# Reordering and pinning of the output-projection tail, second norm and first gate/up products

A Trainium2 kernel in Tile, reviewed for correctness before it was run.

## The reference

~~~python
import jax, jax.numpy as jnp
from jax import lax
import numpy as np
D_MODEL = 1024
BATCH = 1
SEQ = 1024
DEPTH = 1
GRID_W = 64
NA_WIDTH = D_MODEL // 2
NA_HEADS = 8
NA_HEAD_DIM = NA_WIDTH // NA_HEADS
WIN_ROWS_MAX = 8
WIN_COLS = 16
POOL_WIDTH = D_MODEL - NA_WIDTH
POOL_WINDOWS = (2, 4, 8, 16)
POOL_GROUPS = len(POOL_WINDOWS)
POOL_GROUP_DIM = POOL_WIDTH // POOL_GROUPS
MIX_WIDTH = NA_WIDTH + POOL_WIDTH
IN_WIDTH = 3 * NA_WIDTH + POOL_WIDTH
D_FF = -(-8 * D_MODEL // (3 * 256)) * 256
EPS = 1e-6
kernel_name = "hybrid_neighbourhood_attn_multiscale_pool_block"
def rms_norm(x, g):
    xf = x.astype(jnp.float32)
    y = xf * lax.rsqrt(jnp.mean(xf * xf, axis=-1, keepdims=True) + EPS)
    return (y * g.astype(jnp.float32)).astype(x.dtype)
def neighbourhood_attention(q, k, v, rpb):
    B, T, H, Dh = q.shape
    rows = T // GRID_W
    wr = min(WIN_ROWS_MAX, rows)
    q = q.reshape(B, rows, GRID_W, H, Dh)
    k = k.reshape(B, rows, GRID_W, H, Dh)
    v = v.reshape(B, rows, GRID_W, H, Dh)
    row_start = jnp.clip(jnp.arange(rows) - wr // 2, 0, rows - wr)
    cols = jnp.arange(GRID_W)
    col_idx = jnp.clip(cols - WIN_COLS // 2, 0, GRID_W - WIN_COLS)[:, None] + jnp.arange(WIN_COLS)
    col_rel = col_idx - cols[:, None] + (WIN_COLS - 1)
    rpb_cols = rpb.astype(jnp.float32)[:, :, col_rel]
    scale = Dh ** -0.5
    def one_row(r):
        rs = row_start[r]
        kb = lax.dynamic_slice_in_dim(k, rs, wr, axis=1)
        vb = lax.dynamic_slice_in_dim(v, rs, wr, axis=1)
        kg = kb[:, :, col_idx]
        vg = vb[:, :, col_idx]
        qr = lax.dynamic_index_in_dim(q, r, axis=1, keepdims=False)
        row_rel = rs + jnp.arange(wr) - r + (WIN_ROWS_MAX - 1)
        bias = jnp.transpose(rpb_cols[:, row_rel], (0, 2, 1, 3))
        s = jnp.einsum('bqhd,bwqkhd->bhqwk', qr, kg,
                       preferred_element_type=jnp.float32) * scale + bias[None]
        p = jax.nn.softmax(s.reshape(B, H, GRID_W, wr * WIN_COLS), axis=-1)
        p = p.reshape(B, H, GRID_W, wr, WIN_COLS).astype(v.dtype)
        return jnp.einsum('bhqwk,bwqkhd->bqhd', p, vg)
    out = lax.map(one_row, jnp.arange(rows))
    return jnp.moveaxis(out, 0, 1).reshape(B, T, H * Dh)
def multiscale_pool(u, w_pool, pool_scale):
    B, T, C = u.shape
    uf = u.astype(jnp.float32)
    csum = jnp.concatenate([jnp.zeros((B, 1, C), jnp.float32), jnp.cumsum(uf, axis=1)], axis=1)
    t = jnp.arange(T)
    outs = []
    for g, w in enumerate(POOL_WINDOWS):
        sl = slice(g * POOL_GROUP_DIM, (g + 1) * POOL_GROUP_DIM)
        lo = jnp.clip(t - w // 2, 0, T)
        hi = jnp.clip(t + w // 2, 0, T)
        cg = csum[:, :, sl]
        mean = (cg[:, hi] - cg[:, lo]) / (hi - lo).astype(jnp.float32)[:, None]
        outs.append(mean - uf[:, :, sl])
    d = jnp.stack(outs, axis=2).astype(u.dtype)
    y = jnp.einsum('btgc,gcd->btgd', d, w_pool).reshape(B, T, C)
    return y * pool_scale
def setup_inputs(seed: int = 0) -> dict:
    key = jax.random.key(seed)
    ks = jax.random.split(key, 14)
    f32 = jnp.float32
    nrm = lambda k, shape, fan_in: jax.random.normal(k, shape, f32) * fan_in ** -0.5
    gain = lambda k, shape: 1.0 + 0.02 * jax.random.normal(k, shape, f32)
    return {
        "x": jax.random.normal(ks[0], (BATCH, SEQ, D_MODEL), f32),
        "norm1_g": gain(ks[1], (DEPTH, D_MODEL)),
        "w_in": nrm(ks[2], (DEPTH, D_MODEL, IN_WIDTH), D_MODEL),
        "q_norm_g": gain(ks[3], (DEPTH, NA_HEAD_DIM)),
        "k_norm_g": gain(ks[4], (DEPTH, NA_HEAD_DIM)),
        "rpb": 0.1 * jax.random.normal(ks[5], (DEPTH, NA_HEADS, 2 * WIN_ROWS_MAX - 1, 2 * WIN_COLS - 1), f32),
        "w_pool": nrm(ks[6], (DEPTH, POOL_GROUPS, POOL_GROUP_DIM, POOL_GROUP_DIM), POOL_GROUP_DIM),
        "pool_scale": gain(ks[7], (DEPTH, POOL_WIDTH)),
        "w_out": nrm(ks[8], (DEPTH, MIX_WIDTH, D_MODEL), MIX_WIDTH),
        "norm2_g": gain(ks[9], (DEPTH, D_MODEL)),
        "w_gate": nrm(ks[10], (DEPTH, D_MODEL, D_FF), D_MODEL),
        "w_up": nrm(ks[11], (DEPTH, D_MODEL, D_FF), D_MODEL),
        "w_down": nrm(ks[12], (DEPTH, D_FF, D_MODEL), D_FF),
    }
def reference(x, norm1_g, w_in, q_norm_g, k_norm_g, rpb, w_pool, pool_scale, w_out,
              norm2_g, w_gate, w_up, w_down):
    B, T, _ = x.shape
    for l in range(DEPTH):
        h = rms_norm(x, norm1_g[l])
        proj = h @ w_in[l]
        q = proj[..., :NA_WIDTH].reshape(B, T, NA_HEADS, NA_HEAD_DIM)
        k = proj[..., NA_WIDTH:2 * NA_WIDTH].reshape(B, T, NA_HEADS, NA_HEAD_DIM)
        v = proj[..., 2 * NA_WIDTH:3 * NA_WIDTH].reshape(B, T, NA_HEADS, NA_HEAD_DIM)
        u = proj[..., 3 * NA_WIDTH:]
        q = rms_norm(q, q_norm_g[l])
        k = rms_norm(k, k_norm_g[l])
        a = neighbourhood_attention(q, k, v, rpb[l])
        p = multiscale_pool(u, w_pool[l], pool_scale[l])
        x = x + jnp.concatenate([a, p], axis=-1) @ w_out[l]
        h2 = rms_norm(x, norm2_g[l])
        x = x + (jax.nn.silu(h2 @ w_gate[l]) * (h2 @ w_up[l])) @ w_down[l]
    return x
_drawn_inputs = setup_inputs
def setup_inputs(seed=0):
    import zlib
    import numpy as np
    out = dict(_drawn_inputs(seed))
    spreads = {}
    factors = {'norm1_g': 4.401,
     'q_norm_g': 8.0,
     'k_norm_g': 8.0,
     'rpb': 17.868,
     'pool_scale': 4.978,
     'norm2_g': 12.57}
    for name, (base, spread) in spreads.items():
        noise = np.random.default_rng([zlib.crc32(name.encode()), seed]).standard_normal(out[name].shape)
        drawn = base * np.exp(spread * noise) if base else spread * noise
        out[name] = __import__('jax').numpy.asarray(drawn.astype(out[name].dtype))
    for name, factor in factors.items():
        out[name] = (out[name] * factor).astype(out[name].dtype)
    return out
~~~

## The kernel before

This version passed the check below.

Parts that the change does not touch are left out, as marked.

~~~python
from contextlib import ExitStack
from functools import partial
import concourse.bass as bass
import concourse.tile as tile
from concourse import mybir
from concourse._compat import with_exitstack
from concourse.masks import make_identity
F32 = mybir.dt.float32
F32R = mybir.dt.float32r
AF = mybir.ActivationFunctionType
ALU = mybir.AluOpType
AX = mybir.AxisListType
PSUM = bass.MemoryType.PSUM
P = 128
DM = 1024
T = 1024
KC = DM // P
NT = T // P
NPAIR = 4
HD = 64
DFF = 2816
NFC = DFF // P
EPS = 1e-6
NEG = -1.0e30
BIG = 3.0e38
CG0 = [0, 1, 3, 4]
COLPAT = [0, 1, 1, 2]
RQ = [[0, 1], [0, 1, 2], [1, 2, 3], [2, 3]]
KE = 2
W0 = 42
WARM = 17
CYC = [3, 3, 3, 4, 4, 4, 4, 4, 4, 4, 4, 5, 5, 5, 4, 4]
R0 = 22
FIRST = [3, 3, 4, 4, 4, 4, 4, 4, 4, 4, 4]
CYC3 = CYC
WCYC = [1, 4, 4, 1, 1] + [2] * 6 + [3]
POOL_W = [2, 4, 8, 16]
DGROUPS = [3, 4, 4]
NPF = NFC // 2
EARLY = 4
RING = 10
SLOTS = 45
LEADP = 3
@with_exitstack
def hybrid_block(ctx, tc, xT, xt, w1, wu, rpbx, wpool, wout, wgu, wd, sm, out):
    nc = tc.nc
    cp = ctx.enter_context(tc.tile_pool(name="cp", bufs=1))
    dp = ctx.enter_context(tc.tile_pool(name="dp", bufs=1, space=bass.MemoryType.DRAM))
    yd = [dp.tile([2, P, T], F32, name=f"yd_{g}") for g in range(4)]
    sp = ctx.enter_context(tc.tile_pool(name="sp", bufs=SLOTS))
    tq_ = ExitStack()
    tq = tq_.enter_context(tc.tile_pool(name="tq", bufs=3))
    mmp = ctx.enter_context(tc.tile_pool(name="mmp", bufs=3, space=PSUM))
    stp = ctx.enter_context(tc.tile_pool(name="stp", bufs=4, space=PSUM))
    pop = ctx.enter_context(tc.tile_pool(name="pop", bufs=1, space=PSUM))
    def slot(dt, name, shape=None):
        return sp.tile(shape or [P, 1024], dt, tag="t4", name=name)
    def touch(a):
        nc.gpsimd.memset(a.bitcast(F32)[:, 0:1], 0.0)
    def bank(pool, name):
        return pool.tile([P, 512], F32, tag="b", name=name)
    sm_sb = cp.tile([P, 22], F32, name="sm_sb")
    g1_sb, psc_sb, gqk, g2_sb = sm_sb[:, 0:8], sm_sb[:, 8:12], sm_sb[:, 12:14], sm_sb[:, 14:22]
    qscale = cp.tile([P, 1], F32, name="qscale")
    ident = cp.tile([P, P], F32, name="ident")
    make_identity(nc, ident)
    vx = cp.tile([P, NT], F32, name="vx")
    evx = cp.tile([P, NT], F32, name="evx")
    rstd = cp.tile([P, NT], F32, name="rstd")
    pin = pin_act = pin_dve = pin_pool = False
    def mm(*a, **k):
        i = nc.tensor.matmul(*a, **k)
# ... lines 73 to 78 left out
    def rsqrt(pool, y, v, n, nm):
        a = pool.tile([P, max(n, 16)], F32, name=f"rsq_{nm}", tag=f"rsq{n}")[:, :n]
        keep(nc.scalar.activation(a, v, AF.Ln))
        keep(nc.scalar.activation(y, a, AF.Exp, scale=-0.5))
        keepd(nc.vector.tensor_tensor(out=a, in0=y, in1=y, op=ALU.mult))
        keepd(nc.vector.scalar_tensor_tensor(out=a, in0=a, scalar=-0.5, in1=v, op0=ALU.mult, op1=ALU.mult))
        keepd(nc.vector.scalar_tensor_tensor(out=y, in0=a, scalar=1.5, in1=y, op0=ALU.add, op1=ALU.mult))
    def keep(i):
        if pin_act:
            tc.keep_in_program_order(i)
    def keepd(i):
        if pin_dve:
            tc.keep_in_program_order(i)
    def keepp(i):
        if pin_pool:
            tc.keep_in_program_order(i)
    def split(h, l, src):
        keep(nc.scalar.copy(h, src))
        keepd(nc.vector.tensor_tensor(out=l, in0=src, in1=h.bitcast(F32), op=ALU.subtract))
    raws = {}
# ... lines 99 to 104 left out
    def mm3(ps, lh, ll, rh, rl, start, stop):
        mm(ps, lh, rh, start=start, stop=False)
        mm(ps, lh, rl, start=False, stop=False)
        mm(ps, ll, rh, start=False, stop=stop)
    xh, xl = [], []
    wp_h, wp_l = {}, {}
# ... lines 111 to 141 left out
    def cook_x_(k):
# ... lines 143 to 146 left out
        for c in range(0, T, n):
            cs = slice(c, c + n)
            keep(nc.scalar.activation(h[:, cs], raw[:, cs], AF.Copy, scale=g1_sb[:, k : k + 1]))
            keepd(
                nc.vector.scalar_tensor_tensor(
# ... lines 152 to 176 left out
    def proj_pass(p, t, ps, k, i, end):
        ts_ = slice(t * P, t * P + P)
        mm(
            ps[:, :384],
            (xl if i == 2 else xh)[k][:, ts_],
            (wp_l if i == 1 else wp_h)[p, k],
            start=k == 0 and i == 0,
            stop=k == KC - 1 and end,
        )
    def proj_alloc(p):
# ... lines 187 to 198 left out
    def stats_a(p, tt, srcs):
        v8s[p, tt] = []
        for i, src in enumerate(srcs):
            t = 2 * tt + i
            sq = tq.tile([P, 256], F32, name=f"sq_{p}_{t}", tag="sq", bufs=2)
            keep(nc.scalar.activation(sq, src[:, :256], AF.Square))
            s4 = tq.tile([P, 4], F32, name=f"s4_{p}_{t}", tag="s4")
            keepd(
                nc.vector.tensor_reduce(
                    out=s4, in_=sq.rearrange("p (h d) -> p h d", d=HD), axis=AX.X, op=ALU.add
                )
            )
            v8s[p, tt].append(s4)
    def stats_b(p, tt):
        v8 = tq.tile([P, 8], F32, name=f"v8_{p}_{tt}", tag="v8")
        for i, s4 in enumerate(v8s[p, tt]):
            t = 2 * tt + i
            keepd(
                nc.vector.tensor_scalar(
                    out=v8[:, 4 * i : 4 * i + 4],
                    in0=s4,
                    scalar1=1.0 / HD,
                    scalar2=evx[:, t : t + 1],
# ... lines 222 to 226 left out
    def stats_c(p, tt):
        y8 = tq.tile([P, 8], F32, name=f"y8_{p}_{tt}", tag="y8")
        y8s[p, tt] = y8
        rsqrt(tq, y8, v8s.pop((p, tt)), 8, f"q{p}_{tt}")
    def new_qn(p, t):
        return tq.tile([P, 256], F32, name=f"qn_{p}_{t}", tag="qn", bufs=5)
# ... lines 233 to 252 left out
    def proj_vals(p, t0, pss):
        vnh, vnl = vn[p]
        for t, ps in enumerate(pss, t0):
            keep(nc.scalar.activation(vnh[:, t, :], ps[:, 256:384], AF.Copy, scale=rstd[:, t : t + 1]))
            keepd(
                nc.vector.scalar_tensor_tensor(
# ... lines 259 to 271 left out
    def proj_evac_b(p, tt, pool=mmp):
# ... lines 273 to 282 left out
        qi = pt[:, 0:256].rearrange("p (b i) -> p b i", b=4)
        keep(nc.scalar.activation(qo[0], qi, AF.Copy, scale=qscale))
        keepd(
            nc.vector.scalar_tensor_tensor(
# ... lines 287 to 290 left out
    def proj_shift(p):
        vs[p] = tuple(slot(F32R, f"vs{n}_{p}", [P, 2, 4, P]) for n in "hl")
        for nat, sh in zip(vn[p], vs[p]):
            n4 = nat.bitcast(F32).rearrange("p (r c) n -> p r c n", c=2)
            s4 = sh.bitcast(F32)
            nc.sync.dma_start(out=s4[0:96, 0], in_=n4[32:128, :, 0, :])
            nc.sync.dma_start(out=s4[96:128, 0], in_=n4[0:32, :, 1, :])
            nc.sync.dma_start(out=s4[0:32, 1], in_=n4[96:128, :, 0, :])
            nc.sync.dma_start(out=s4[32:128, 1], in_=n4[0:96, :, 1, :])
    mixf = {}
    wps = []
    def u_pool(up, hook):
        ones = up.tile([P, P], F32, name="ones", bufs=1)
        nc.gpsimd.memset(ones, 1.0)
        edge = up.tile([P, 4, 16], F32, name="edge", bufs=1)
        for g, w in enumerate(POOL_W):
            h = w // 2
            for t in range(h):
                nc.gpsimd.memset(edge[:, g, t : t + 1], w / float(t + h))
            for t in range(1, h):
                nc.gpsimd.memset(edge[:, g, 8 + t : 9 + t], w / float(w - t))
        rb = slot(F32, "rstd_bc")
        for half in range(2):
            ps = bank(stp, f"rb_{half}")
            dg = up.tile([P, 4, P], F32, name=f"dg_{half}", tag="dg", bufs=1)
            for i in range(4):
# ... lines 317 to 319 left out
                )
            mm(ps, ones, dg.rearrange("p i n -> p (i n)"), start=True, stop=True)
            nc.vector.tensor_copy(rb[:, half * 512 : half * 512 + 512], ps)
        us = {}
        def u_mm(g):
            wh, wl = wus[g]
            u = up.tile([P, T + 32], F32, name=f"u_{g}", tag="u")
            us[g] = u
            nc.gpsimd.memset(u[:, 0:16], 0.0)
            nc.gpsimd.memset(u[:, T + 16 : T + 32], 0.0)
            uv = u[:, 16 : 16 + T].rearrange("p (r k c e) -> p r c k e", r=4, k=4, c=8)
            rv = rb.rearrange("p (r c k e) -> p r c k e", r=4, c=8, k=4)
            for half in range(2):
# ... lines 333 to 337 left out
                for i in range(2):
                    R = 2 * half + i
# ... lines 340 to 342 left out
        def u_win(g):
# ... lines 344 to 348 left out
            while step < w:
                nx = up.tile([P, T + 32], F32, name=f"pw_{g}_{step}", tag="pw")
# ... lines 351 to 381 left out
            for half in range(2):
                ps = bank((stp, pop)[half], f"py_{g}_{half}")
                hs = slice(half * 512, half * 512 + 512)
                mm3(ps, wph, wpl, dh[:, hs], dl[:, hs], True, True)
                pv = ps.rearrange("p (r k c e) -> p r k c e", r=2, k=4, c=8)
                for i in range(2):
                    nc.scalar.activation(
                        yv[:, 2 * half + i], pv[:, i], AF.Copy, scale=psc_sb[:, g : g + 1]
                    )
            ys = [slot(F32R, f"y{nm}_{g}") for nm in "hl"]
            split(*ys, y)
            for nm in range(2):
                nc.gpsimd.dma_start(out=yd[g][nm], in_=ys[nm].bitcast(F32))
        for g in range(4):
            if g < 2:
# ... lines 397 to 413 left out
    up = su.enter_context(tc.tile_pool(name="up", bufs=2))
# ... lines 415 to 418 left out
    for _ in range(WARM):
        mm(ps[:, :256], warm[:, :P], warm, start=True, stop=True)
    for i in range(4):
        if i:
# ... lines 423 to 428 left out
    fetch(("wp",), wpool, [P, 4, P])
    pin_act = pin_dve = True
    for i in range(4):
        if i:
            cook_w1(0, i)
            cook_x(2 * i)
        else:
            g = cook_w1_(0, 0)
            next(g)
            for _ in cook_x_(0):
                next(g, None)
        cook_x(2 * i + 1)
    ssx = cp.tile([P, NT], F32, name="ssx")
    for t in range(NT):
        raw = raws.pop(("xt", t))
        keep(nc.scalar.activation(raw, raw, AF.Square, accum_out=ssx[:, t : t + 1]))
    pin_act = pin_dve = False
    fetch_wu(1)
    proj_alloc(0)
    pj = [bank(pl, f"pj_0_{t}") for t, pl in enumerate((mmp, mmp, mmp, stp, stp, pop, stp, stp))]
    pin = True
    for k in range(KC):
        ts = range(8 if k < KE else 6)
# ... lines 452 to 459 left out
    for t in (6, 7):
        for k in range(KE, KC):
            proj_mm(0, t, pj[t], k)
    pin_act = pin_dve = True
    stats_a(0, 0, pj[:2])
    keepd(nc.vector.tensor_scalar(out=vx, in0=ssx, scalar1=1.0 / DM, scalar2=EPS, op0=ALU.mult, op1=ALU.add))
# ... lines 466 to 486 left out
    pair(2)
    pin = pin_act = pin_dve = False
    def hook(tt):
        proj_evac_b(0, tt)
# ... lines 491 to 502 left out
    def load_bias(p, b):
        for H in range(2):
# ... lines 505 to 507 left out
            nb = ap.tile([P, 2, 384], F32, name=f"nb_{p}_{b}_{H}", tag="nb", bufs=4)
            nc.sync.dma_start(out=nb, in_=rpbx[p, COLPAT[b], :, H])
            nc.gpsimd.tensor_scalar(out=nb, in0=nb, scalar1=-1.0, scalar2=1.0, op0=ALU.mult, op1=ALU.mult)
            nbs[p, b, H] = nb
    blocks = [(p, b) for p in range(NPAIR) for b in range(4)]
    es = {}
    HH = [(H, j) for H in range(2) for j in range(2)]
    def scores(p, b):
# ... lines 516 to 531 left out
        for H in range(2):
            sm = tp.tile([P, 2], F32, name=f"sm_{p}_{b}_{H}", tag="sm")
            r = tp.tile([P, 2], F32, name=f"r_{p}_{b}_{H}", tag="r")
            for j in range(2):
                e[H, j] = tp.tile([P, 384], F32, name=f"e_{p}_{b}_{H}_{j}", tag="e", bufs=8)
                m = tp.tile([P, 1], F32, name=f"m_{p}_{b}_{H}_{j}", tag="m", bufs=4)
# ... lines 538 to 551 left out
            for j in range(2):
                a = e[H, j]
                def norm(out, in0, s1):
                    nc.gpsimd.tensor_scalar(
                        out=out, in0=in0, scalar1=s1, scalar2=1.0, op0=ALU.mult, op1=ALU.mult
                    )
# ... lines 558 to 575 left out
    def values(p, b):
        po = bank(pop, f"po_{p}_{b}")
        pv = po.rearrange("p (j n) -> p j n", j=2)
        for R in range(4):
# ... lines 580 to 586 left out
            ph, pl = (a[:, :, base : base + nq] for a in pthl)
            mm(dst, vh, ph, start=R == 0, stop=False, skip_group_check=True)
            mm(dst, vh, pl, start=False, stop=False, skip_group_check=True)
            mm(dst, vl, ph, start=False, stop=R == 3, skip_group_check=True)
        mv = mixf[p].rearrange("p (q b i) -> p q b i", q=4, b=4)
        for j in range(2):
# ... lines 593 to 615 left out
    def g_proj(p):
# ... lines 617 to 619 left out
        def finish(t, ps):
            qns[t] = take(p, t, ps)
            if t % 2:
                proj_evac_a(p, t // 2, [qns.pop(t - 1), qns.pop(t)])
                if t > 1 and not (last and t == 7):
                    proj_evac_b(p, t // 2 - 1)
        def together(ts, hook):
# ... lines 627 to 685 left out
    def first_mix(cs):
        alloc_mix(cs, (0,))
        split_mix(cs[0], 0, nc.gpsimd, nc.vector)
        split_mix(cs[1], 0, nc.scalar, nc.vector)
    def first_wo(kk):
# ... lines 691 to 714 left out
    def w_out(t, nh, cs, n):
# ... lines 716 to 718 left out
        for i, c in enumerate(cs):
# ... lines 720 to 728 left out
            yield
        x = x2[o // 2 + 4 * hf][:, o % 2]
        nc.vector.tensor_tensor(out=x, in0=ps, in1=x, op=ALU.add)
    def load_x2(n):
        x2.append(slot(F32, f"x2_{n}", [P, 2, 512]))
        q, hs = 2 * (n % 4), slice(n // 4 * 512, n // 4 * 512 + 512)
        nc.sync.dma_start(out=x2[n], in_=xT[q : q + 2, :, hs].rearrange("c p n -> p c n"))
    six = (4, 5, 6, 7, 0, 1)
    eight = six + (2, 3)
    x2 = []
    def g_dense():
        for p in range(1, 4):
# ... lines 741 to 750 left out
        for i in range(len(six)):
            for g in gs:
                next(g)
                yield
        for g in gs:
            next(g, None)
        yield from w_out(3, 0, six, 0)
        cook_wo(2, 1)
# ... lines 759 to 764 left out
        for t in range(4):
            for i, _ in enumerate(w_out(t, 1, six, 0)):
                if i % 3 == 2 and t == 0:
                    split_mix(i // 3, 1)
                yield
# ... lines 770 to 777 left out
        for t in (4, 5):
            gs[t - 4] = w_out(t, 0, eight, 0)
            for _ in six:
                next(gs[t - 4])
                yield
        tail.extend(gs[:2])
    tail = []
    def run(n):
        for _ in range(n):
            if next(dense, "end") in ("wo", "end"):
                return True
        return False
    dense = g_dense()
    pin = True
    run(R0)
    u_win(3)
    su.close()
    sa = ExitStack()
    ap = sa.enter_context(tc.tile_pool(name="ap", bufs=1))
    tp = sa.enter_context(tc.tile_pool(name="tp", bufs=3))
    pthl = [ap.tile([P, 2, 640], F32R, name=f"pt_{h}") for h in "hl"]
    load_bias(0, 0)
    def more(u):
        if u < 11:
            run(FIRST[u])
        elif u < 43:
            run((CYC if u < 27 else CYC3)[(u - 11) % 16])
        elif u == 43:
            run(1000)
        elif u > W0:
            run(WCYC[min(u - W0 - 1, len(WCYC) - 1)])
    for v in range(len(blocks) + 1):
        step(v, more)
    run(1000)
    values(*blocks[-1])
    pin = False
    sa.close()
    alloc_mix((3,))
    for hf in range(2):
        split_mix(3, hf)
    tq_.close()
    rg = ctx.enter_context(tc.tile_pool(name="rg", bufs=RING))
    x2d = [dp.tile([P, 2, 512], F32, name=f"x2d_{t}") for t in range(NT)]
    gsd = [dp.tile([7, P, 512], F32, name=f"gsd_{f}") for f in range(NPF)]
    op_ = ctx.enter_context(tc.tile_pool(name="op", bufs=1))
    ones = op_.tile([P, P], F32R, name="ones2")
    nc.gpsimd.memset(ones.bitcast(F32), 1.0)
    ACTO = {}
    def act_op(o):
        ACTO[o] = [
            [slot(F32R, f"b{o}_{q}_{nm}", [P, 2, 512]) for nm in "hl"] for q in range(2)
        ]
    n2, ps2 = {}, {}
    def tok_split(src, nm):
        hl = slot(F32R, f"sq_hl_{nm}", [P, 2, 512])
        split(hl[:, 0], hl[:, 1], src)
        return hl
    def tok_sum(hf, hl, first, last):
        if first:
            ps2[hf] = bank(pop, f"ss_{hf}")
        for n in range(2):
            mm(ps2[hf], ones, hl[:, n], start=first and n == 0, stop=last and n == 1)
    def store(hf, q):
        nc.scalar.dma_start(out=x2d[q + 4 * hf], in_=x2[q + 4 * hf])
    acc = {}
    def square(hf, q):
        s = slot(F32, f"sq_{hf}_{q}", [P, 2, 512])
        keep(nc.scalar.activation(s, x2[q + 4 * hf], AF.Square))
        if q:
            keepp(nc.gpsimd.tensor_tensor(out=acc[hf], in0=acc[hf], in1=s, op=ALU.add))
        else:
            acc[hf] = s
    def fold(hf):
        a = acc[hf]
        keepp(nc.gpsimd.tensor_tensor(out=a[:, 0], in0=a[:, 0], in1=a[:, 1], op=ALU.add))
        return tok_split(a[:, 0], f"a{hf}")
    def square1(s, i):
        keep(nc.scalar.activation(s[:, i], x2[7][:, i], AF.Square))
        return tok_split(s[:, i], f"s{i}")
    def scale2(hf):
        n = slot(F32, f"n2_{hf}", [P, 2, 512])
        n2[hf] = y = slot(F32, f"y2_{hf}", [P, 512])
        v, a = n[:, 0], n[:, 1]
        keepd(
            nc.vector.tensor_scalar(
                out=v, in0=ps2[hf], scalar1=1.0 / DM, scalar2=EPS, op0=ALU.mult, op1=ALU.add
            )
        )
        keep(nc.scalar.activation(a, v, AF.Ln))
        keep(nc.scalar.activation(y, a, AF.Exp, scale=-0.5))
        keepd(nc.vector.tensor_tensor(out=a, in0=y, in1=y, op=ALU.mult))
        keepd(nc.vector.scalar_tensor_tensor(out=a, in0=a, scalar=-0.5, in1=v, op0=ALU.mult, op1=ALU.mult))
        keepd(nc.vector.scalar_tensor_tensor(out=y, in0=a, scalar=1.5, in1=y, op0=ALU.add, op1=ALU.mult))
    def norm2(hf, *qs):
        for q in qs:
            x = x2[q + 4 * hf]
            for i in range(2):
                k = 2 * q + i
                keepd(
                    nc.vector.scalar_tensor_tensor(
                        out=x[:, i],
                        in0=x[:, i],
                        scalar=g2_sb[:, k : k + 1],
                        in1=n2[hf],
                        op0=ALU.mult,
                        op1=ALU.mult,
                    )
                )
    def split_op(o, q, src):
        split(*ACTO[o][q], src)
    def sub(out, a, b_):
        keepd(nc.vector.tensor_tensor(out=out, in0=a, in1=b_, op=ALU.subtract))
    MF = [(m, f) for f in range(NPF) for m in range(2)]
    raww, sums, wop = {}, {}, {}
    def fetch_w(i):
        m, f = MF[i]
        raww[i] = []
        for j in range(2):
            r = slot(F32, f"raw_{'gu'[m]}_{f}_{j}", [P, 2, 512])
            nc.sync.dma_start(out=r, in_=wgu[m, f, j])
            raww[i].append(r)
        (r0, r1) = raww[i]
        sums[i] = {"11": r0[:, 0], "12": r1[:, 0], "22": r1[:, 1], "s3": r0[:, 1], "s4": r1[:, 0]}
    def sum_4(i):
        x = sums[i]["12"]
        keepp(nc.gpsimd.tensor_tensor(out=x, in0=x, in1=sums[i]["s2"], op=ALU.subtract))
    def sum_w(i, eng=nc.gpsimd, keep_=keepp):
        m, f = MF[i]
        r0, r1 = raww[i]
        sa = slot(F32, f"sa_{m}_{f}", [P, 2, 512])
        s1, s2 = sa[:, 0], sa[:, 1]
        tt = eng.tensor_tensor
        keep_(tt(out=s1, in0=r0[:, 1], in1=r1[:, 1], op=ALU.add))
        keep_(tt(out=s2, in0=s1, in1=r0[:, 0], op=ALU.subtract))
        keep_(tt(out=r0[:, 1], in0=r0[:, 0], in1=r0[:, 1], op=ALU.subtract))
        sums[i]["s1"], sums[i]["s2"] = s1, s2
    def cook_w(i, o):
        if i < EARLY and o in ("11", "12"):
            w = rg.tile([P, 2, 512], F32R, tag="w", name=f"w_{i}_{o}")
        else:
            w = slot(F32R, f"w_{i}_{o}", [P, 2, 512])
        wop[i, o] = w
        if o == "s4" and i >= EARLY:
            sum_4(i)
        split(w[:, 0], w[:, 1], sums[i][o])
    def product(i, ps, wo_, bo, chain, parts=range(4)):
        w = wop.pop((i, wo_))
        for k in range(4):
            h, l = ACTO[bo][k // 2]
            sl = slice(k * P, k * P + P)
            ops = ((w[:, 0, sl], h[:, k % 2]), (w[:, 0, sl], l[:, k % 2]), (w[:, 1, sl], h[:, k % 2]))
            for n, (x, y) in enumerate(ops):
                mm(
                    ps,
                    x,
                    y,
                    start=k == n == 0 and not chain,
                    stop=k == 3 and n == 2,
                    skip_group_check=chain,
                )
    res = {}
    def new_res(i):
        m, f = MF[i]
        res[i] = [
            rg.tile([P, 2, 512], F32, tag="w", name=f"{'gu'[m]}r_{f}_{c}") for c in range(2)
        ]
    def add(out, ps, b_):
        keepd(nc.vector.tensor_tensor(out=out, in0=ps, in1=b_, op=ALU.add))
    def settle(i, c, l, src):
        if i % 2 == 0:
            keep(nc.scalar.activation(res[i][c][:, l], src, AF.Silu))
        else:
            g = res[i - 1][c][:, l]
            eng, k = (nc.vector, keepd) if c == l == 0 else (nc.gpsimd, keepp)
            k(eng.tensor_tensor(out=res[i][c][:, l], in0=src, in1=g, op=ALU.mult))
    def first(i, ps):
        product(i, ps, "11", "11", False)
        new_res(i)
        keep(nc.scalar.copy(res[i][0][:, 1], ps))
    def second(i, ps):
        product(i, ps, "12", "21", True)
        if i >= EARLY:
            settle(i, 0, 0, ps)
    def part_y(i, y, hook=None):
        u2 = res[i][0][:, 1]
        ps = bank(y, f"y_{i}")
        product(i, ps, "s2", "t2", False)
        if hook:
            hook("s2")
        add(u2, ps, u2)
    zw = {}
    def part_z(i, z, hook=None):
        pz = bank(z, f"z_{i}")
        product(i, pz, "s3", "t3", False)
        if hook:
            hook("s3")
        add(res[i][1][:, 1], pz, res[i][0][:, 1])
        zw[i] = [pz]
    def part_w(i, w, hook=None):
        u3 = res[i][1][:, 1]
        pw = bank(w, f"w_{i}")
        product(i, pw, "s1", "t1", False)
        if hook:
            hook("s1")
        add(u3, pw, u3)
        settle(i, 1, 1, u3)
        zw[i].append(pw)
    def part_4(i, hook=None):
        a, b_ = res[i]
        pz = zw[i][0]
        product(i, pz, "22", "t4", True)
        if hook:
            hook("22")
        add(b_[:, 0], pz, a[:, 1])
        settle(i, 1, 0, b_[:, 0])
    def part_5(i, hook=None):
        u2, pw = res[i][0][:, 1], zw.pop(i)[1]
        product(i, pw, "s4", "22", True)
        if hook:
            hook("s4")
        add(u2, pw, u2)
        settle(i, 0, 1, u2)
    def park(i):
        f = MF[i][1]
        a, b_ = res[i]
        sa, sb = res[i - 1]
        tt = lambda **k: keepp(nc.gpsimd.tensor_tensor(**k))
        tt(out=sa[:, 0], in0=a[:, 1], in1=b_[:, 1], op=ALU.add)
        tt(out=sa[:, 1], in0=sa[:, 0], in1=a[:, 0], op=ALU.subtract)
        tt(out=sb[:, 0], in0=a[:, 0], in1=a[:, 1], op=ALU.subtract)
        tt(out=sb[:, 1], in0=b_[:, 0], in1=sa[:, 1], op=ALU.subtract)
        d = gsd[f].rearrange("o p n -> p o n")
        nc.gpsimd.dma_start(out=d[:, 0:1], in_=a[:, 0:1])
        nc.gpsimd.dma_start(out=d[:, 1:3], in_=b_)
        nc.gpsimd.dma_start(out=d[:, 3:5], in_=sa)
        nc.gpsimd.dma_start(out=d[:, 5:7], in_=sb)
        del res[i], res[i - 1]
    def w_full(t, nh, cs=eight, n=2):
        for _ in w_out(t, nh, cs, n):
            pass
    pin = pin_pool = True
    for nh in range(2):
        for t in range(4):
            w_full(t, nh, (2, 3), 1)
            if t % 2:
                store(0, 2 * nh + t // 2)
                square(0, 2 * nh + t // 2)
    for g in tail:
        for _ in g:
            pass
    hl = fold(0)
    for i in range(2):
        fetch_w(i)
        cook_w(i, "11")
        cook_w(i, "12")
        sum_w(i)
    for o in ("11", "21"):
        act_op(o)
    store(1, 0)
    square(1, 0)
    w_full(6, 0)
    tok_sum(0, hl, True, True)
    scale2(0)
    for q in range(4):
        norm2(0, q)
        split_op("11" if q < 2 else "21", q % 2, x2[q])
    w_full(7, 0)
    store(1, 1)
    square(1, 1)
    fetch_w(2)
    cook_w(2, "11")
    cook_w(2, "12")
    sum_w(2)
    for i in range(2):
        sum_4(i)
    for t in (4, 5):
        w_full(t, 1)
    store(1, 2)
    square(1, 2)
    hl = [fold(1)]
    sum_4(2)
    s67 = slot(F32, "sq_1_3", [P, 2, 512])
    w_full(6, 1)
    hl.append(square1(s67, 0))
    w_full(7, 1)
    pin_act = pin_dve = True
    hl.append(square1(s67, 1))
    store(1, 3)
    tok_sum(1, hl[0], True, False)
    tok_sum(1, hl[1], False, False)
    xs = [bank(stp, f"x_{i}") for i in range(EARLY)]
    first(0, xs[0])
    tok_sum(1, hl[2], False, True)
    scale2(1)
    first(1, xs[1])
    fetch_w(3)
    act_op("t2")
    norm2(1, 0, 2)
    cook_w(3, "11")
    cook_w(3, "12")
    second(0, xs[0])
    settle(0, 0, 0, xs[0])
    second(1, xs[1])
    t2 = [slot(F32, f"t2_{q}", [P, 2, 512]) for q in range(2)]
    sub(x2[0], x2[4], x2[0])
    sub(t2[0], x2[6], x2[0])
    norm2(1, 1, 3)
    split_op("t2", 0, t2[0])
    cook_w(0, "s2")
    first(2, xs[2])
    first(3, xs[3])
    second(2, xs[2])
    second(3, xs[3])
    sub(x2[1], x2[5], x2[1])
    sub(t2[1], x2[7], x2[1])
    settle(1, 0, 0, xs[1])
    split_op("t2", 1, t2[1])
    cook_w(1, "s2")
    cook_w(2, "s2")
    settle(2, 0, 0, xs[2])
    settle(3, 0, 0, xs[3])
    part_y(0, mmp)
    act_op("t3")
    sub(x2[4], x2[6], x2[4])
    split_op("t3", 0, x2[4])
    sum_w(3, nc.vector, keepd)
    sum_4(3)
    cook_w(3, "s2")
    part_y(1, mmp)
    sub(x2[5], x2[7], x2[5])
    part_y(2, mmp)
    cook_w(0, "s3")
    split_op("t3", 1, x2[5])
    act_op("t1")
    cook_w(0, "s1")
    split_op("t1", 0, x2[0])
    part_y(3, pop)
    split_op("t1", 1, x2[1])
    cook_w(1, "s3")
    part_z(0, stp)
    cook_w(1, "s1")
    part_w(0, stp)
    cook_w(2, "s3")
    part_z(1, stp)
    act_op("t4")
    sub(x2[2], x2[2], t2[0])
    cook_w(2, "s1")
    part_w(1, stp)
    sub(x2[3], x2[3], t2[1])
    cook_w(3, "s3")
    part_z(2, mmp)
    split_op("t4", 0, x2[2])
    cook_w(3, "s1")
    part_w(2, mmp)
    split_op("t4", 1, x2[3])
    cook_w(0, "22")
    part_z(3, mmp)
    act_op("22")
    for q in range(2):
        split_op("22", q, x2[6 + q])
    cook_w(0, "s4")
    part_w(3, pop)
    cook_w(1, "22")
    part_4(0)
    cook_w(1, "s4")
    part_5(0)
    fetch_w(4)
    cook_w(2, "22")
    part_4(1)
    cook_w(2, "s4")
    part_5(1)
    fetch_w(5)
    cook_w(4, "11")
    cook_w(3, "22")
    sum_w(4)
    park(1)
    part_4(2)
    cook_w(4, "12")
    cook_w(3, "s4")
    part_5(2)
    cook_w(4, "s2")
    part_4(3)
    cook_w(4, "s3")
    cook_w(4, "s1")
    part_5(3)
    sum_w(5)
    park(3)
    cook_w(4, "22")
    cook_w(4, "s4")
    pin = pin_act = pin_dve = pin_pool = False
    sets = ((stp, stp, stp, stp), (mmp, mmp, mmp, pop))
    for i in range(EARLY, len(MF)):
        if i + 2 < len(MF):
            fetch_w(i + 2)
            sum_w(i + 2)
        def after(o):
            if i + 1 < len(MF):
                cook_w(i + 1, o)
        x, *yzw = sets[i % 2]
        ps = bank(x, f"x_{i}")
        first(i, ps)
        after("11")
        part_y(i, yzw[0], after)
        part_z(i, yzw[1], after)
        part_w(i, yzw[2], after)
        second(i, ps)
        after("12")
        part_4(i, after)
        part_5(i, after)
        if i % 2:
            park(i)
    u2t = [slot(F32, f"u2_{c}", [P, 2, 512]) for c in range(2)]
    U2 = [u2t[c // 2][:, c % 2] for c in range(4)]
    def quad(c, i, l):
        return x2[c // 2 + 2 * l + 4 * i][:, c % 2]
    ORDER = ((0, "11"), (1, "21"), (4, "t2"), (5, "t3"), (2, "t4"), (3, "t1"), (6, "22"))
    SUMS = {"t2": (("t1", "12", "11"), ("t2", "22", "t1")), "t3": (("t3", "22", "12"), ("t4", "21", "t2"))}
    halves, wq, opnd = [], [], {}
    f0 = 0
    for gn in DGROUPS:
        halves.append([(f0 + n, min(2, gn - n)) for n in range(0, gn, 2)])
        wq.append({})
        f0 += gn
    def quads(g, *qs):
        for q in qs:
            r, cc = int(q[0]) - 1, int(q[1]) - 1
            wq[g][q] = []
            for p0, n in halves[g]:
                w = slot(F32, f"raw_d_{q}_{p0}", [P, 2, 512])[:, :n]
                nc.sync.dma_start(out=w, in_=wd[r, cc, :, p0 : p0 + n])
                wq[g][q].append(w)
        if "12" in qs:
            wq[g]["t2"] = [slot(F32, f"dt2_{p0}", [P, 2, 512])[:, :n] for p0, n in halves[g]]
            wq[g]["t1"], wq[g]["t3"], wq[g]["t4"] = (wq[g][q] for q in ("11", "12", "21"))
    rawa = {}
    def load_a(g, o):
# ... lines 1214 to 1219 left out
    def split_a(g, o, x):
        p0, n = halves[g][x]
        a = [slot(F32R, f"a{o}_{p0}_{nm}", [P, 2, 512])[:, :n] for nm in "hl"]
        split(*a, rawa[g, o][x])
        opnd[g, o, x] = a
    def split_b(g, o, bo, x):
        p0, n = halves[g][x]
        b_ = []
        for nm in "hl":
            if nm == "h" or g == 0:
                t = rg.tile([P, 2, 512], F32R, tag="w", name=f"db{bo}_{p0}_{nm}")
            else:
                t = slot(F32R, f"db{bo}_{p0}_{nm}", [P, 2, 512])
            b_.append(t[:, :n])
        split(*b_, wq[g][bo][x])
        opnd[g, bo, x] = b_
    def block_sum(g, o, a, b_, x):
        w = wq[g]
        keepd(nc.vector.tensor_tensor(out=w[o][x], in0=w[a][x], in1=w[b_][x], op=ALU.subtract))
    loads, works = [], []
    for g in range(len(DGROUPS)):
# ... lines 1241 to 1267 left out
    def down(g, ps, c, o, bo, chain, n0=0, n1=512):
        sl = slice(c * P, c * P + P)
        gn = DGROUPS[g]
        for y in range(gn):
            (ah, al), (bh, bl) = opnd[g, o, y // 2], opnd[g, bo, y // 2]
            three = ((ah, bh), (ah, bl), (al, bh))
            for n, (a, b_) in enumerate(three):
                mm(
                    ps,
                    b_[:, y % 2, sl],
                    a[:, y % 2, n0:n1],
                    start=y == n == 0 and not chain,
                    stop=y == gn - 1 and n == 2,
                    skip_group_check=chain,
                )
    def ship(c, i, l, n0=0, n1=512):
        nc.sync.dma_start(
            out=out[c // 2 + 2 * l + 4 * i, :, c % 2, n0:n1], in_=quad(c, i, l)[:, n0:n1]
        )
    def dadd(out, ps, b_):
        keepd(nc.vector.tensor_tensor(out=out, in0=ps, in1=b_, op=ALU.add))
    A, B = sets
    PLAN = ((A, False), (A, True), (B, False), (A, False), (A, True), (B, False), (B, True))
    DEST = (None, (0, 0), None, (1, 1), (1, 0), (1, 1), (0, 1))
    for f in loads[0]:
        f()
    upto(ends[1])
    pin_act = pin_dve = pin = True
    for t in range(NT):
        x2[t] = slot(F32, f"x2r_{t}", [P, 2, 512])
        nc.sync.dma_start(out=x2[t], in_=x2d[t])
    rate = (len(stream) - ends[1]) / (4 * (len(works) - 3))
    banks = None
    for n in range(len(works)):
# ... lines 1302 to 1306 left out
        if not chain:
            banks = [bank(pool[c], f"p{'aabccdd'[k]}_{g}_{c}") for c in range(4)]
        if last and k == 5:
            spare = bank(A[0], "pd_end")
        for c in range(4):
            step_ = 256 if last and k > 4 and c == 3 else 512
            for n0 in range(0, 512, step_):
                n1 = n0 + step_
                ps = spare if n0 else banks[c]
                down(g, ps[:, n0:n1], c, o, bo, chain, n0, n1)
                if DEST[k] is None:
                    if n == 0:
                        keep(nc.scalar.copy(U2[c], ps))
                    else:
                        dadd(U2[c], ps, U2[c])
# ... lines 1322 to 1324 left out
                if last:
                    if k == 2:
                        for i, l in ((1, 1), (1, 0), (0, 1)):
                            q = quad(c, i, l)
                            nc.gpsimd.tensor_tensor(out=q, in0=q, in1=U2[c], op=ALU.add)
                    elif k and k != 3:
                        ship(c, *DEST[k], n0, n1)
            upto(ends[1] + LEADP + int(rate * (4 * n + c + 1)))
# ... lines 1333 to 1356 left out
):
# ... lines 1358 to 1367 left out
    small += [np.tile(np.asarray(g)[0], 2)[None] for g in (q_norm_g, k_norm_g)]
# ... lines 1369 to 1380 left out
    }
    nc = bacc.Bacc("TRN2", target_bir_lowering=False, num_devices=1, dynamic_dma_scratch_size=1024)
    args = [
        nc.dram_tensor(f"in_{n}", a.shape, mybir.dt.from_np(a.dtype), kind="ExternalInput").ap()
        for n, a in arrays.items()
    ]
    out = nc.dram_tensor("out_x", (NT, P, 2, 512), F32, kind="ExternalOutput").ap()
    nc.scalar.add_instruction(
        mybir.InstLoadActFuncSet(name=nc.get_next_instruction_name(), act_func_set_id=6, ins=[], outs=[])
    )
    with tile.TileContext(nc, schedule_with_timeline_sim=True) as tc:
        hybrid_block(tc, *args, out)
    r = run_bass_kernel_spmd(nc, [{f"in_{n}": a for n, a in arrays.items()}], core_ids=[0])
# ... lines 1394 to 1397 left out
~~~

## The change

The change tightens the hand-made schedule between the attention output projection and the first Strassen-style gate/up products. It issues one more step of the two half-finished `w_out` accumulations early, and it pins ScalarE from `scale2(0)` on. It also puts the `store` and `park` DMAs into the kept order of their queues. The norm, operand splits, token sums and weight differences move so that TensorE has work while the other engines catch up, with the arithmetic left as it was.

~~~diff
--- before.py
+++ after.py
@@ -837,9 +837,9 @@
             ps2[hf] = bank(pop, f"ss_{hf}")
         for n in range(2):
             mm(ps2[hf], ones, hl[:, n], start=first and n == 0, stop=last and n == 1)
     def store(hf, q):
-        nc.scalar.dma_start(out=x2d[q + 4 * hf], in_=x2[q + 4 * hf])
+        keep(nc.scalar.dma_start(out=x2d[q + 4 * hf], in_=x2[q + 4 * hf]))
     acc = {}
     def square(hf, q):
         s = slot(F32, f"sq_{hf}_{q}", [P, 2, 512])
         keep(nc.scalar.activation(s, x2[q + 4 * hf], AF.Square))
@@ -916,9 +916,9 @@
             w = rg.tile([P, 2, 512], F32R, tag="w", name=f"w_{i}_{o}")
         else:
             w = slot(F32R, f"w_{i}_{o}", [P, 2, 512])
         wop[i, o] = w
-        if o == "s4" and i >= EARLY:
+        if o == "s4" and i > EARLY:
             sum_4(i)
         split(w[:, 0], w[:, 1], sums[i][o])
     def product(i, ps, wo_, bo, chain, parts=range(4)):
         w = wop.pop((i, wo_))
@@ -1006,17 +1006,19 @@
         tt(out=sa[:, 1], in0=sa[:, 0], in1=a[:, 0], op=ALU.subtract)
         tt(out=sb[:, 0], in0=a[:, 0], in1=a[:, 1], op=ALU.subtract)
         tt(out=sb[:, 1], in0=b_[:, 0], in1=sa[:, 1], op=ALU.subtract)
         d = gsd[f].rearrange("o p n -> p o n")
-        nc.gpsimd.dma_start(out=d[:, 0:1], in_=a[:, 0:1])
-        nc.gpsimd.dma_start(out=d[:, 1:3], in_=b_)
-        nc.gpsimd.dma_start(out=d[:, 3:5], in_=sa)
-        nc.gpsimd.dma_start(out=d[:, 5:7], in_=sb)
+        keepp(nc.gpsimd.dma_start(out=d[:, 0:1], in_=a[:, 0:1]))
+        keepp(nc.gpsimd.dma_start(out=d[:, 1:3], in_=b_))
+        keepp(nc.gpsimd.dma_start(out=d[:, 3:5], in_=sa))
+        keepp(nc.gpsimd.dma_start(out=d[:, 5:7], in_=sb))
         del res[i], res[i - 1]
     def w_full(t, nh, cs=eight, n=2):
         for _ in w_out(t, nh, cs, n):
             pass
     pin = pin_pool = True
+    for g in tail:
+        next(g)
     for nh in range(2):
         for t in range(4):
             w_full(t, nh, (2, 3), 1)
             if t % 2:
@@ -1036,39 +1038,39 @@
     store(1, 0)
     square(1, 0)
     w_full(6, 0)
     tok_sum(0, hl, True, True)
+    pin_act = True
     scale2(0)
-    for q in range(4):
-        norm2(0, q)
-        split_op("11" if q < 2 else "21", q % 2, x2[q])
     w_full(7, 0)
     store(1, 1)
     square(1, 1)
     fetch_w(2)
+    for q in range(4):
+        norm2(0, q)
+        split_op("11" if q < 2 else "21", q % 2, x2[q])
     cook_w(2, "11")
     cook_w(2, "12")
     sum_w(2)
-    for i in range(2):
-        sum_4(i)
+    sum_4(0)
     for t in (4, 5):
         w_full(t, 1)
+    square(1, 2)
     store(1, 2)
-    square(1, 2)
     hl = [fold(1)]
-    sum_4(2)
     s67 = slot(F32, "sq_1_3", [P, 2, 512])
     w_full(6, 1)
     hl.append(square1(s67, 0))
     w_full(7, 1)
-    pin_act = pin_dve = True
+    pin_dve = True
     hl.append(square1(s67, 1))
     store(1, 3)
-    tok_sum(1, hl[0], True, False)
-    tok_sum(1, hl[1], False, False)
+    for i in (1, 2):
+        sum_4(i)
     xs = [bank(stp, f"x_{i}") for i in range(EARLY)]
     first(0, xs[0])
-    tok_sum(1, hl[2], False, True)
+    for i in range(3):
+        tok_sum(1, hl[i], i == 0, i == 2)
     scale2(1)
     first(1, xs[1])
     fetch_w(3)
     act_op("t2")
@@ -1096,15 +1098,15 @@
     cook_w(2, "s2")
     settle(2, 0, 0, xs[2])
     settle(3, 0, 0, xs[3])
     part_y(0, mmp)
-    act_op("t3")
-    sub(x2[4], x2[6], x2[4])
-    split_op("t3", 0, x2[4])
     sum_w(3, nc.vector, keepd)
     sum_4(3)
     cook_w(3, "s2")
+    act_op("t3")
+    sub(x2[4], x2[6], x2[4])
     part_y(1, mmp)
+    split_op("t3", 0, x2[4])
     sub(x2[5], x2[7], x2[5])
     part_y(2, mmp)
     cook_w(0, "s3")
     split_op("t3", 1, x2[5])
@@ -1152,8 +1154,9 @@
     sum_w(4)
     park(1)
     part_4(2)
     cook_w(4, "12")
+    sum_4(4)
     cook_w(3, "s4")
     part_5(2)
     cook_w(4, "s2")
     part_4(3)
~~~

## The check

The check is the build for the chip, then a run in the instruction-level simulator with its race detector on. The run must end, and the outputs must be finite and agree with the reference within bounds. The ways it can end:

A. it passes
B. a data race: two accesses to the same memory (SBUF, PSUM or DRAM) that nothing orders, a PSUM bank conflict among them
C. a semaphore race: a wait that different increments can meet, or an increment or clear that is not ordered with a wait and can change what the wait sees
D. deadlock or hang: instructions wait on each other for ever, whether the build finds the cycle, the simulator stops, or the run times out
E. NaN or inf turns up in an output or on the way
F. wrong values: finite, but they differ from the reference by more than the check allows
G. a read of memory that was never written or still holds another tile's data, or an access out of bounds
H. the build refuses the kernel: no space, an operand or instruction that the hardware rules do not allow, or a check of the builder such as low-precision accumulation
I. the chip stops the program with an error

## The review, before the run

The change moves and pins instructions and adds no new arithmetic. Tile derives its waits from traced order. The questions are therefore whether a moved line crosses a value it reads or overwrites, and whether slots or kept chains can lock.

**`sum_4` (least margin for value errors).** It overwrites `r1[:, 0]`, which serves as both `"12"` and `"s4"`. It must run exactly once, after `cook_w(i, "12")` and `sum_w(i)` and before `cook_w(i, "s4")`.
- i = 0: still after the first cooking loop.
- i = 1, 2: now after `store(1, 3)`. Both `"12"` cooks and both `sum_w` calls are earlier, and both `"s4"` cooks are much later.
- i = 3: `sum_w(3, nc.vector, keepd)` and `sum_4(3)` stay adjacent, after `cook_w(3, "12")`.
- i = 4: the guard is now `i > EARLY`, so `cook_w(4, "s4")` no longer subtracts. The explicit `sum_4(4)` follows `cook_w(4, "12")` and `sum_w(4)`. One subtraction, not zero or two.
- i ≥ 5: the guard still fires, with `after("12")` before `part_5`.

**Tail.** Each generator in `tail` was advanced six times over `eight`, so c = 2 and 3 remain. `next(g)` issues c = 2 and yields. The later `for _ in g` issues c = 3 and the add into `x2[4]`. Nothing after `pin = pin_pool = True` split chunk 2 in the old version either, so its operands are ready here. Both banks were already open, so no new bank is taken. The Trainium skill's PSUM page says a starting matmul clears bits only in its own bank and quadrants, so interleaved groups in other banks do no harm.

**In-place `x2`.** `norm2(0, q)` moves past `w_full(7, 0)`, which writes `x2[5]`; `norm2(0, ·)` touches `x2[0..3]`, already stored. `sub(x2[4], x2[6], x2[4])` still follows `sub(x2[0], x2[4], x2[0])`, and its split still follows it. `store(1, 2)` and `square(1, 2)` both only read `x2[6]`.

**Token sums.** All three `tok_sum(1, …)` calls now follow `first(0, xs[0])`. The start flag is on i = 0 and the stop on i = 2. `ss_1` is in `pop` and `xs` in `stp`; `ss_0` was read by `scale2(0)` long before. No sp tile is first written between the old and new places, so the longer life of `hl` costs nothing.

**Slots (45).** Part of `w_out` is hidden, so this count assumes one slot per chunk and half for mix and wo. At the start there are 16 wo, 10 mix and 8 x2: 34. At `scale2(0)` there are about 40.
- The old order then wanted 8 split tiles before `w_full(7, 0)` freed the nh = 0 weights. That relied on TensorE running ahead.
- The new order frees 8 first: 32, then 34 with `fetch_w(2)`, and about 43 after the splits and `sum_w(2)`. `w_full(7, 1)` then frees about 16.
- If wo is not divided by nh, ScalarE stalls in the splits. TensorE still finishes `w_full(·, 1)`, because its operands exist and the DVE adds are not kept. Slots return, so there is no cycle.
- Around t3, the two t3 slots are taken after `part_y(1)` frees one, so the peak does not rise.

**Ring (10).** Six cooked weights, then one result half per `first`. The relative order with `cook_w(3, …)` is unchanged, and the peak before `part_z` is 8.

**Kept chains.** Each edge follows traced order, so it cannot close a cycle with data edges. ScalarE's early pin covers `scale2(0)`, `square(1, 1)`, splits and cooks, all with earlier producers. `park(1)`'s DMAs wait for results settled earlier, in the Pool order or on VectorE. `park` in the later loop is unpinned, as `pin_pool` is False there.

**DRAM.** `x2d` and `gsd` are tracked tiles; their later reads are unchanged.

**Numerics.** Operand values and accumulation order within each group are the same.

The place that deserves the least trust is `keep(nc.scalar.dma_start(…))` and `keepp(nc.gpsimd.dma_start(…))`. No visible line kept a DMA before. `dma_start` yields an instruction on the issuing engine, so it should be accepted. Next is the slot margin under the earlier ScalarE pin.

Chances: A 88%, B 2%, C 1%, D 4%, E 0.5%, F 1.5%, G 1%, H 1.5%, I 0.5%.
Forecast: A.

## The result

The version passed the check. It also gave the right result on a Trainium2 chip.

## Which parts matter

Each of these was run through the same check:

- the change without its part at lines 841 to 841 (from `nc.scalar.dma_start(out=x2d[q + 4 * hf], in_=x2[q + 4 * hf])`) of the kernel before: passed the check
- the change without its part at lines 920 to 1013 (from `if o == "s4" and i >= EARLY:`) of the kernel before: gave wrong values ("output 0 (1, 1024, 1024): relative error 1.716e-01 (under 2e-2 is asked for); farthest at (0, 989, 376): -3.2951431274414062 for 164.87310791015625")
- the change without its part at lines 1019 to 1043 (from `for nh in range(2):`) of the kernel before: gave wrong values ("output 0 (1, 1024, 1024): relative error 1.372e-01 (under 2e-2 is asked for); farthest at (0, 242, 422): -296.728515625 for -444.9156799316406")

## Why

The change moves lines and pins queues. The values hold because every moved step that overwrites its own input still runs exactly once for each index, between the same reads. That no slot or kept chain locks is known from the check, not from a count that the code as printed can settle.

**`sum_4(4)`.** `sum_4` does `out=x, in0=x, in1=sums[i]["s2"]` with subtract. Here `x` is `r1[:, 0]`, the buffer behind both `"12"` and `"s4"`.
- It must follow `cook_w(4, "12")`, which needs the raw block, and `sum_w(4)`, which makes `s2`. It must precede `cook_w(4, "s4")`.
- The new explicit `sum_4(4)` sits in that span. The guard `i > EARLY` with `EARLY = 4` stops `cook_w` from subtracting again.

The run without lines 920 to 1013 keeps `i >= EARLY` beside the explicit call. `s2` is then subtracted twice for product 4, and the check found wrong values (1.716e-01).
- `"s4"` is used only in `part_5`, which adds into `res[i][0][:, 1]`, the second token half. The reported farthest element, at token 989, fits that.
- This run also dropped the kept order of the `park` DMAs. The runs do not separate the two, but the double subtraction follows from the code and a queue order would not change this arithmetic.

**`norm2(0, q)`.** It multiplies `x2[q]` in place by `g2_sb` and `n2[0]`, and `split_op` then fills `"11"` and `"21"`. The change deletes the loop after `scale2(0)` and puts it after `fetch_w(2)`.

The run without lines 1019 to 1043 keeps the old loop while the new one is present. `x2[0..3]` is then scaled twice and split again, and the check found wrong values (1.372e-01).
- The farthest element, token 242, lies in the first half, the one held by `x2[0..3]`.
- That run also lost the two `next(g)` calls and `pin_act = True`. The first only brings forward a step that the later `for _ in g` would do, and the second only fixes ScalarE's order.

In the full change the single loop is safe where it stands. The lines it moved behind are `w_full(7, 0)`, `store(1, 1)`, `square(1, 1)` and `fetch_w(2)`, and the one `x2` tile they touch is `x2[5]`. `x2[0..3]` was stored to `x2d` earlier, so the residual copy is unscaled.

**Other moves.**
- `sum_4(1)` and `sum_4(2)` still follow their `"12"` cooks and precede their `"s4"` cooks.
- `sub(x2[4], x2[6], x2[4])` still follows the read of `x2[4]` in `sub(x2[0], x2[4], x2[0])`, and its split still follows it.
- The three `tok_sum(1, …)` calls open with `i == 0` and close with `i == 2`, all before `scale2(1)` reads the bank. `first(0, xs[0])` now runs before them, into a `stp` bank, while the sum is in `pop`.

**Pinned DMAs.** The run without the `keep` on `store` passed, and so did the full change. That pin is accepted by the build and is not needed to pass the check.

**Small slips that would break it (not run).**
- `sum_4(4)` placed before `cook_w(4, "12")` would feed a reduced block to the `"12"` product.
- The guard changed without the explicit call would leave `"s4"` raw.

**Not settled.** No run shows the slot margin of the 45-slot pool. No run separates the `park` pins, the earlier ScalarE pin or the early `next(g)` from the edits beside them. The moves after line 1043 were not left out in any run. Nothing shown measures whether the new order is faster.

## On a chip

A simulator pass alone does not prove that the chip gives the right result. Here the result states that this version also gave the right result on a Trainium2 chip; how many runs were made and how fast it ran are not shown.

## The review in hindsight

The forecast was right. The step that the runs bear out most directly is the case-by-case count of `sum_4`, headed "least margin for value errors" and closed for i = 4 with "One subtraction, not zero or two". The run that kept the old guard beside the explicit call agrees that this is a place where a half-made change gives wrong numbers.

For `norm2(0, q)` the review checked what the loop moved past, but did not say that it must appear only once. The partial run, which kept the old loop beside the new one, gave wrong values, so the count matters for this in-place step too. The diff does delete the old loop, so the conclusion stands.

The slot count rests on stated assumptions about lines left out above. The pass is consistent with it but does not confirm its figures. The closing paragraph placed least trust in the kept DMAs. The run without the pin on `store` passed as the full change did, so that one made no difference to the check. The `park` pins were not run apart.

## What to carry to other kernels

When a schedule change moves an update that overwrites its own input, count how often it runs for each index and check that it lies after the last read of the old value and after its other operands are made, and before the first read of the new value. Where waits are not derived from the traced order, check also that something enforces that order, such as a semaphore wait or an explicit drain. Where a guard inside a helper is traded for an explicit call, the two edits must land together: keeping the old guard beside the new call gave finite wrong values here. The same holds for a loop that is deleted in one place and inserted in another.
